# A change to a kernel

A Trainium2 kernel in raw Bass. Each change is traced through the code before it is run; then its result is given, and at the end why.

## The inputs

From the reference program:

~~~python
D_MODEL = 1024
BATCH = 1
SEQ = 128
DEPTH = 1
DEC_BATCH = 1
DEC_SEQ = 2048
PAST_LEN = 128
GRID_W = 64
D_MIX = D_MODEL
D_RNN = D_MIX // 2
D_HY = D_MIX - D_RNN
N_RNN_HEADS = 8
RNN_HEAD_DIM = D_RNN // N_RNN_HEADS
RG_CONV_W = 4
RG_C = 8.0
HY_CONV_W = 3
HY_ORDER = 2
HY_BANDS = 16
HY_EMB = 1 + 2 * HY_BANDS
HY_FH = 64
HY_DECAY_TARGET = 1e-2
HY_DECAY_PCT_SHORT = 0.3
HY_DECAY_PCT_LONG = 1.5
D_FF = ((8 * D_MODEL // 3 + 127) // 128) * 128
FFN_CONV_W = 3
D_IN = 2 * D_RNN + 3 * D_HY
N_MOD = 6
EPS = 1e-6
kernel_name = 'hymba_rglru_hyena_prefix_dit_step'
~~~

The reference program's inputs, by name, type and shape:

~~~text
x_prompt: float32 [1, 128, 1024]
x_sample: float32 [1, 2048, 1024]
state_rglru: float32 [1, 1, 2, 512]
c: float32 [1, 1024]
c_ctx: float32 [1024]
w_ada: float32 [1, 1024, 6144]
b_ada: float32 [1, 6144]
g_norm1: float32 [1, 1024]
g_norm2: float32 [1, 1024]
w_in: float32 [1, 1024, 2560]
rg_conv_w: float32 [1, 4, 512]
rg_conv_b: float32 [1, 512]
rg_gate_w: float32 [1, 2, 2, 8, 64, 64]
rg_gate_b: float32 [1, 2, 2, 512]
rg_a: float32 [1, 2, 512]
hy_conv_w: float32 [1, 3, 1536]
hy_conv_b: float32 [1, 1536]
hf_w1: float32 [1, 33, 64]
hf_b1: float32 [1, 64]
hf_w2: float32 [1, 64, 64]
hf_b2: float32 [1, 64]
hf_w3: float32 [1, 64, 2048]
hf_freq: float32 [1, 2, 64]
hy_bias: float32 [1, 2, 512]
g_rnn_out: float32 [1, 512]
g_hy_out: float32 [1, 512]
w_out: float32 [1, 1024, 1024]
w_up: float32 [1, 1024, 5632]
ffn_conv_w: float32 [1, 3, 3, 2816]
ffn_conv_b: float32 [1, 2816]
w_down: float32 [1, 2816, 1024]
g_final: float32 [1024]
~~~

## The kernel

This version passes the check below. Parts that the changes do not touch are left out, as marked.

~~~python
import math
from contextlib import ExitStack
import numpy as np
import concourse.bass as bass
from concourse import mybir
from concourse.alu_op_type import AluOpType as ALU
F32 = mybir.dt.float32
F32R = mybir.dt.float32r
ACT = mybir.ActivationFunctionType
P = 128
D_MODEL = 1024
KM = D_MODEL // P
# ... lines 13 to 17 left out
CT = D_RNN // P
D_FF = 2816
KF = D_FF // P
HY_BANDS = 16
HY_EMB = 1 + 2 * HY_BANDS
HY_FH = 64
# ... lines 24 to 28 left out
TILE_BLOCKS = [(0, 4), (4, 4), (8, 4), (12, 3), (15, 2)]
TOKEN_BLOCKS = [(first * P, count * P) for first, count in TILE_BLOCKS]
NB = len(TOKEN_BLOCKS)
CTX_AT = SEQ_LAT
TT = T // P
POS_LAT, POS_CTX = 2 * SEQ_LAT, 2 * SEQ_CTX
POS = POS_LAT + POS_CTX
POS_HALF = POS // 2
# ... lines 37 to 46 left out
LAT, CTX = 0, 1
# ... lines 48 to 52 left out
UNITS = ([(kind, n) for ct in range(CT) for kind, n in (("x", ct), ("y", ct), ("h", 2 * ct), ("h", 2 * ct + 1))]
         + [("h", n) for n in range(2 * CT, 3 * CT)])
PAD_AT_LAT, PAD_AT_CTX = 2, 2 + SEQ_LAT + 3
# ... lines 56 to 69 left out
def weight_buffers(sb, sem, zero, tag):
    return {
# ... lines 72 to 77 left out
        "ready": sem(f"{tag}_w_ready"),
        "block_done": sem(f"{tag}_block_done"),
    }
def weight_split(nc, pool, wb, n, u, first=False, free=None):
# ... lines 82 to 86 left out
    nc.gpsimd.tensor_tensor(wb["lo"][:, u], wb["whole"][:], wb["hi"][:, u].bitcast(F32),
                            ALU.subtract).then_inc(wb["ready"], 1)
ADA_CHUNKS, MLP_SLOTS = ADA_EARLY // 512, 4
HOME_AFTER = 4 * CT + 2
LAST_PARTS = [(2, [(0, 1000, 0)]), (4, [(1000, 1880, 1000)]),
# ... lines 92 to 98 left out
def in_proj(nc, sem, d, keep):
    with ExitStack() as ctx:
        def sb(name, shape, dt=F32):
            return ctx.enter_context(nc.sbuf_tensor(name, shape, dt))
# ... lines 103 to 113 left out
        work = sb("softplus_work", [P, 6, 2 * CT])
# ... lines 115 to 170 left out
        squared, mean_ready, root_ready, rstd_ready, row_scaled, turned, value_ready, hi_ready, lo_ready = (
# ... lines 172 to 193 left out
        with nc.Block() as block:
            @block.sync
            def _(sp):
# ... lines 197 to 206 left out
                def load_row(t):
                    if t >= 8:
                        before = next(b for b, (first, count) in enumerate(TILE_BLOCKS) if t - 8 < first + count)
                        sp.wait_ge(turned, KM * before + KM)
# ... lines 211 to 216 left out
                for half in range(2):
                    at = half * HY_FH
                    to, of = slice(at, at + HY_FH), slice(half * POS_HALF, half * POS_HALF + POS_HALF)
                    sp.dma_start(w1[at:at + HY_EMB, to], d["mlp_w1"]).then_inc(mlp_loaded, 16)
                    sp.dma_start(w2[to, to], d["mlp_w2"]).then_inc(mlp_loaded, 16)
# ... lines 222 to 229 left out
                sp.wait_ge(wb["ready"], 1)
# ... lines 231 to 243 left out
                for n in range(N_IN):
# ... lines 245 to 251 left out
                    if n + 2 < N_IN:
                        sp.wait_ge(wb["ready"], n + 2)
# ... lines 254 to 256 left out
                    if n == HOME_AFTER:
# ... lines 258 to 261 left out
                        for way in range(2):
                            half = slice(way * HY_FH, way * HY_FH + HY_FH)
                            to, of = by_position(keep["hidden"][half]), by_position(d["hidden"])
                            sp.dma_start(to[:, 0:32, half], of[:, 0:32, half]).then_inc(home_loaded, 16)
                            sp.dma_start(to[:, 32 + way], of[:, 32 + way]).then_inc(home_loaded, 16)
# ... lines 267 to 273 left out
                early = LAST_PARTS[-2][1][0][1]
                sp.dma_start(d["pre"][pre_slot(*UNITS[N_IN - 1])][:, :early], result[:, :early]).then_inc(parts_stored, 16)
                sp.wait_ge(result_ready, stores_before(N_IN))
                sp.dma_start(d["pre"][pre_slot(*UNITS[N_IN - 1])][:, early:], result[:, early:]).then_inc(result_stored, 16)
# ... lines 278 to 283 left out
            def _(act):
                def evict(n):
                    kind, _ = UNITS[n]
                    if kind == "y":
                        if stores_before(n):
                            act.wait_ge(result_stored, 16 * stores_before(n))
                        for b, (s, w) in enumerate(TOKEN_BLOCKS):
                            act.wait_ge(wb["block_done"], n * NB + b + 1)
                            nc.scalar.activation(result[:, s:s + w], banks[:, b, :w],
                                                 ACT.Gelu_apprx_tanh).then_inc(bank_free, 1)
                        act.wait_ge(bank_free, n * NB + NB)
                        act.sem_inc(result_ready, 1)
                        return
                    if stores_before(n):
                        act.wait_ge(result_ready, stores_before(n))
                    if x_before(n):
                        act.wait_ge(x_ready, x_before(n))
                    for b, (s, w) in enumerate(TOKEN_BLOCKS):
                        act.wait_ge(wb["block_done"], n * NB + b + 1)
                        for at, width, m in segments(s, w):
                            to = at + (PAD_AT_LAT if m == LAT else PAD_AT_CTX - CTX_AT)
                            last = nc.scalar.activation(padded[:, to:to + width], banks[:, b, at - s:at - s + width],
                                                        ACT.Copy)
                        last.then_inc(bank_free, 1)
                def gates(ct, direction):
# ... lines 309 to 314 left out
                    for gate in range(2):
                        at = gb0 + (2 * direction + gate) * CT + ct
                        for b, (s, w) in enumerate(TOKEN_BLOCKS):
                            n = gate_number(ct, direction, gate, b)
                            act.wait_ge(gate_mm, n + 1)
                            if gate == 0:
                                to = root[:, s:s + w]
                            elif direction == 0:
                                to = gated_x[:, s:s + w]
                            else:
                                to = gate_i[:, b % 2, :w]
# ... lines 326 to 377 left out
                def evict_first(i):
# ... lines 379 to 385 left out
                    for at, width, m in segments(s, w):
                        to = at + (PAD_AT_LAT if m == LAT else PAD_AT_CTX - CTX_AT)
# ... lines 388 to 393 left out
                nc.scalar.activation(work[:, 1, :], work[:, 0, :], ACT.Exp).then_inc(act_done, 1)
# ... lines 395 to 431 left out
                act.wait_ge(lo_ready, KM * NB)
# ... lines 433 to 442 left out
            def _(dve):
                own = Steps(dve, tap_done)
                def convolve_last(n):
                    kind, tile = UNITS[n]
# ... lines 447 to 468 left out
                def convolve(n):
                    kind, tile = UNITS[n]
# ... lines 471 to 477 left out
                    for tap in range(first_tap, 4):
# ... lines 479 to 495 left out
                        else:
                            last.then_inc(x_ready if kind == "x" else result_ready, 1)
# ... lines 498 to 555 left out
                def build_pick():
                    for group in range(4):
                        at = ident[:, COND_COLS * group:COND_COLS * group + 2]
                        if group:
                            dve.wait_ge(pick_ready, group)
# ... lines 561 to 584 left out
                def mean(b):
# ... lines 586 to 588 left out
                    nc.vector.tensor_scalar(at, at, 1.0 / D_MODEL, EPS, ALU.mult, ALU.add).then_inc(mean_ready, 1)
# ... lines 590 to 597 left out
                def value(b, k):
# ... lines 599 to 602 left out
                    if n >= 4:
                        dve.wait_ge(lo_ready, n - 3)
# ... lines 605 to 610 left out
                def low(b, k):
                    n = KM * b + k
                    dve.wait_ge(hi_ready, n + 1)
                    nc.vector.tensor_tensor(in_block(xl_first, xl_rest, b, k), by_tile(values(n), b),
                                            in_block(xh_first, xh_rest, b, k).bitcast(F32),
                                            ALU.subtract).then_inc(lo_ready, 1)
# ... lines 617 to 664 left out
            def _(pool):
# ... lines 666 to 696 left out
                pool.wait_ge(wb["ready"], N_IN)
                for n, part in enumerate((upper[:, :33, :HY_FH], upper[:, 32, HY_FH:], lower[:, :32, HY_FH:], lower[:, 33])):
                    nc.gpsimd.memset(part, 0.0).then_inc(filled, 1)
                    pool.wait_ge(filled, FILLED["act_c"] + n + 1)
            @block.tensor
            def _(pe):
                def chunk(c):
# ... lines 704 to 706 left out
                    for k in range(KM):
                        group = k % 4
# ... lines 709 to 749 left out
                def first_product(i, k):
                    u, b = FIRST_UNITS[i]
                    if k == 0:
                        pe.wait_ge(wb["ready"], u + 1)
# ... lines 754 to 759 left out
                    pe.wait_ge(lo_ready, KM * b + k + 1)
                    product(banks[:, i % NB], b, u, [k])
                def unit(n):
                    pe.wait_ge(wb["ready"], n + 1)
# ... lines 764 to 835 left out
CONV_CHAIN = CONV_FIRST + CONV_MIDDLE + CONV_LAST
FILTER_CHAIN = FILTER_FIRST + FILTER_SECOND
# ... lines 838 to 861 left out
def eighths(t, j, apart):
    order = "p (h a b) -> p h a b" if apart else "p (a h b) -> p h a b"
    return t[:, :SEQ_LAT].rearrange(order, h=2, b=32)[:, :, :, 8 * j:8 * j + 8]
def hyena(nc, sem, d, keep, finished):
    with ExitStack() as ctx:
        def sb(name, shape, dt=F32):
            return ctx.enter_context(nc.sbuf_tensor(name, shape, dt))
# ... lines 869 to 909 left out
        def each_turn(engine, batch, both=True):
# ... lines 911 to 916 left out
            for turn in range(2 * CT):
                ct, order = divmod(turn, 2)
                for stage, j in (FIRST_TURN if turn == 0 else BOTH if turn < 2 * CT - 1 else SEND_FIRST + ONLY_CONV):
                    batch(stage, j, ct, order, turn, turn + 1)
        def sends_before(stage, j, turn, f_turn):
            return (f_turn if stage == "f_first" else turn) * 2 + j // 4
        with nc.Block() as block:
            @block.sync
            def _(sp):
# ... lines 926 to 930 left out
                def load_gates(ct, order):
                    sp.dma_start(gates[:], d["pre"][ct + (1 + order) * CT]).then_inc(gates_loaded, 16)
# ... lines 933 to 937 left out
                def batch(stage, j, ct, order, turn, f_turn):
# ... lines 939 to 953 left out
                    elif stage == "bulk_first" and turn:
                        wait_for_turn(turn - 1)
                        if order == 0:
                            store_z(ct - 1)
                        load_gates(ct, order)
                    elif stage == "bulk_last" and ct + 1 < CT:
                        if order == 1:
# ... lines 961 to 974 left out
            def _(pe):
                def batch(stage, j, ct, order, turn, f_turn):
                    if (stage, j) in CONV_CHAIN:
                        at = CONV_CHAIN.index((stage, j))
                        bank = conv_bank[:, at % 4, :]
                        if at >= 4:
                            before, jb = CONV_CHAIN[at - 4]
                            pe.wait_ge(biased if before == "back2" else out[before], turn * BATCHES[before] + jb + 1)
                        elif turn:
                            pe.wait_ge(biased, turn * 4 - 3 + at)
                    elif (stage, j) in FILTER_CHAIN:
                        at = FILTER_CHAIN.index((stage, j))
                        bank = filter_bank[:, at % 3]
                        before, jb = FILTER_CHAIN[at - 3 if at >= 3 else 21 + at]
                        if at >= 3:
                            pe.wait_ge(out[before], f_turn * 8 + (jb + 1))
                            if before == "f_second":
                                pe.wait_ge(re_ready, f_turn * 9 + (jb + 2))
                        elif turn is not None:
                            pe.wait_ge(out[before], f_turn * 8 + (jb - 7))
                            if before == "f_second":
                                pe.wait_ge(re_ready, f_turn * 9 + (jb - 7))
                    four = lambda t: t.rearrange("p (q c) -> p q c", q=4)
                    if stage == "turn_rows":
                        if order == 0:
# ... lines 1000 to 1002 left out
                        for q in range(4):
                            last = pe.transpose(four(bank)[:, q], (v, z)[order][:, 4 * j + q:SEQ_LAT:16], ident[:])
# ... lines 1005 to 1036 left out
                    elif stage == "taps":
                        if j == 0 and f_ct(order, turn, ct):
                            pe.wait_ge(w3_loaded, f_ct(order, turn, ct) * 16)
                        for q in range(4):
                            rt = 4 * j + q
                            last = pe.matmul(four(bank)[:, q], hidden[:, rt * P:rt * P + P],
                                             w3[:, f_order(order, turn)], start=True, stop=True)
# ... lines 1044 to 1055 left out
                    elif stage == "ctx_turn":
                        if order == 0:
# ... lines 1058 to 1061 left out
                        last = pe.transpose(ctx_bank[:, 0, :P], (v, z)[order][:, CTX_AT:T], ident[:])
                    elif stage == "ctx_forward":
                        pe.wait_ge(out["ctx_turn"], turn + 1)
                        pe.wait_ge(out["ctx_taps"], taps_done(turn))
                        for part in range(2):
                            last = pe.matmul(ctx_bank[:, 0, P * part:P * part + P], ctx_fwd[:, 0, part], ctx_rows[:],
                                             start=True, stop=True)
                    elif stage == "ctx_back":
# ... lines 1070 to 1072 left out
                        for part in range(2):
                            last = pe.matmul(ctx_bank[:, 1, :P], ctx_y[:, part], ctx_inv[:, part],
                                             start=(part == 0), stop=(part == 1))
                    elif stage == "ctx_taps":
                        if turn is not None:
                            pe.wait_ge(out["ctx_turn"], turn + 1)
                        for half in range(2):
                            last = pe.matmul(ctx_bank[:, 1, P * half:P * half + P],
                                             hidden[:, POS_LAT + half * P:POS_LAT + half * P + P],
                                             w3[:, f_order(order, turn)], start=True, stop=True)
                    elif stage == "ctx_filter":
# ... lines 1084 to 1088 left out
                        for part in range(2):
                            for half in range(2):
                                last = pe.matmul(ctx_bank[:, 0, P * part:P * part + P], ctx_fwd[:, half, part],
                                                 ctx_taps[:, half], start=(half == 0), stop=(half == 1))
                    elif stage == "ada":
# ... lines 1094 to 1098 left out
                        for k in range(KM):
                            group = k % 4
                            q = slice(COND_COLS * group, COND_COLS * group + COND_COLS)
# ... lines 1102 to 1111 left out
            def _(act):
                def batch(stage, j, ct, order, turn, f_turn):
# ... lines 1114 to 1140 left out
                    elif stage == "second":
# ... lines 1142 to 1146 left out
                        to = swapped[:, j % 2].rearrange("p q c -> p (q c)")
                        nc.scalar.activation(to[0:64], bank[64:128], ACT.Copy)
                        nc.scalar.activation(to[64:128], bank[0:64], ACT.Copy).then_inc(swap_ready, 1)
# ... lines 1150 to 1153 left out
                    elif stage == "f_second":
                        act.wait_ge(mm[stage], f_turn * 8 + j + 1)
                        to = f_re[:, 4 * j:4 * j + 4].rearrange("p q c -> p (q c)")
                        nc.scalar.activation(to[0:64], filtered[0:64], ACT.Copy)
                        last = nc.scalar.activation(to[64:128], filtered[0:64], ACT.Copy).then_inc(re_ready, 1)
# ... lines 1159 to 1187 left out
            def _(pool):
# ... lines 1189 to 1191 left out
                def batch(stage, j, ct, order, turn, f_turn):
# ... lines 1193 to 1198 left out
                    elif stage == "back2":
# ... lines 1200 to 1204 left out
                        nc.gpsimd.tensor_tensor(eighths(z, j, order == 0),
# ... lines 1206 to 1209 left out
            def _(dve):
                def batch(stage, j, ct, order, turn, f_turn):
# ... lines 1212 to 1214 left out
                    bias = params[:, bass.ds(ct + (hb0 + order * CT), 1)]
# ... lines 1216 to 1226 left out
                    elif stage == "back2":
# ... lines 1228 to 1230 left out
                        nc.vector.scalar_tensor_tensor(
                            out=gated[:, j % 2].rearrange("p (m b) -> p m b", b=8),
                            in0=(v, z)[order][:, :SEQ_LAT].rearrange("p (m b) -> p m b", b=32)[:, :, 8 * j:8 * j + 8], scalar=bias,
                            in1=bank.rearrange("p (b m) -> p m b", b=8), op0=ALU.mult, op1=ALU.add).then_inc(biased, 1)
                    elif stage == "taps":
                        if j == 0 and f_ct(order, turn, ct):
                            dve.wait_ge(decay_loaded, f_ct(order, turn, ct) * 16)
# ... lines 1238 to 1242 left out
                    elif stage == "f_second":
# ... lines 1244 to 1246 left out
                        to = flat4(f_im[:, 4 * j:4 * j + 4])
                        nc.vector.tensor_copy(to[64:128], filtered[64:128])
                        last = nc.vector.tensor_scalar(to[0:64], filtered[64:128], -1.0, None, ALU.mult)
# ... lines 1250 to 1262 left out
                    elif stage == "ctx_forward":
                        dve.wait_ge(mm[stage], turn + 1)
                        u_re, u_im = ctx_bank[:, 0, 0:P], ctx_bank[:, 0, P:2 * P]
                        for part, (p, q, op) in enumerate(((0, 1, ALU.subtract), (1, 2, ALU.add))):
                            done = turn * 4 + 2 * part
                            nc.vector.tensor_tensor(ctx_y[:, part], u_re, ctx_f[:, p], ALU.mult)
                            nc.vector.tensor_tensor(ctx_tmp[:, part], u_im, ctx_f[:, q], ALU.mult).then_inc(ctx_step, 1)
                            dve.wait_ge(ctx_step, done + 1)
                            last = nc.vector.tensor_tensor(ctx_y[:, part], ctx_y[:, part], ctx_tmp[:, part], op)
# ... lines 1272 to 1274 left out
                    elif stage == "ctx_back":
                        dve.wait_ge(mm[stage], turn + 1)
                        dve.wait_ge(gates_loaded, turn * 16 + 16)
                        nc.vector.scalar_tensor_tensor(out=ctx_tmp[:, 0], in0=(v, z)[order][:, CTX_AT:], scalar=bias,
# ... lines 1279 to 1299 left out
def f_order(order, turn):
    return 0 if turn is None else 1 - order
def f_ct(order, turn, ct):
    return 0 if turn is None else ct + order
# ... lines 1304 to 1306 left out
UP_BLOCKS = [(0, 4), (4, 4), (8, 4), (12, 3), (15, 2)]
def spread_columns(pe, bank, column, ident, tiles):
    for n in range(tiles):
        last = pe.matmul(bank[:, n * P:n * P + P], column(n).broadcast_to([P, P]), ident[:], start=True, stop=True)
    return last
DOWN_ORDER = [TT - 1] + list(range(TT - 1))
# ... lines 1313 to 1327 stand in the diff
        m["h"] = sb("down_h", [P, 3, DOWN_WIDE])
        m["hh"], m["hl"] = sb("down_h_hi", [P, 2, DOWN_WIDE], F32R), sb("down_h_lo", [P, 2, DOWN_WIDE], F32R)
        m["gated"] = sb("down_gated", [P, 512])
# ... lines 1331 to 1346 stand in the diff
    column, gate, gain, h, hh, hl, gated = (memory[q] for q in ("column", "gate", "gain", "h", "hh", "hl", "gated"))
    banks = up["banks"]
    w_loaded = [sem(f"down_w_loaded{slot}") for slot in range(3)]
    h_loaded = [sem(f"down_h_loaded{slot}") for slot in range(3)]
    x_loaded = [sem(f"down_x_loaded{slot}") for slot in range(4)]
    stored = [sem(f"y_stored{slot}") for slot in range(4)]
    w_hi, w_ready, h_hi, h_ready, k_done, tile_done, half_done, sum_ready = (sem("down_" + q) for q in (
        "w_hi", "w_ready", "h_hi", "h_ready", "k_done", "tile_done", "half_done", "sum_ready"))
    gate_loaded, gain_loaded, gate_done, added, squared, mean_ready, root_ready, rstd_ready, result_ready = (
        sem("down_" + q) for q in ("gate_loaded", "gain_loaded", "gate_done", "added", "squared", "mean_ready",
                                   "root_ready", "rstd_ready", "result_ready"))
    steps = [(g, k) for g in range(len(DOWN_GROUPS)) for k in range(KF)]
    work = [down_work(g) for g in range(len(DOWN_GROUPS))]
    LAST = TT - 1
    def x(slot):
# ... lines 1362 to 1369 stand in the diff
        first, count = DOWN_ORDER[DOWN_GROUPS[g][0]], len(DOWN_GROUPS[g])
        if g == 0:
            return [(0, (TT - 1) * P, P), (P, 0, 2 * P)]
        return [(0, first * P, count * P)]
    def width(g):
        return len(DOWN_GROUPS[g]) * P
    def h_count(slot, n):
        return 16 * sum(len(tokens(steps[i][0])) for i in range(slot, n + 1, 3))
    def wait_for_step(engine, n):
        g, k = steps[n]
        if k == KF - 1:
            engine.wait_ge(tile_done, DOWN_GROUPS[g][-1] + 1)
        else:
            engine.wait_ge(k_done, n + 1 - g)
# ... lines 1384 to 1400 stand in the diff
            sp.dma_start(x(i % 4), d["x1"][DOWN_ORDER[i]]).then_inc(x_loaded[i % 4], 16)
        def load_gate(m):
            sp.dma_start(gate[:], d["gate_rows"][m].unsqueeze(0).broadcast_to([P, D_MODEL])).then_inc(gate_loaded, 16)
# ... lines 1404 to 1418 stand in the diff
        sp.wait_ge(up["gate_rows_stored"], 32)
# ... lines 1420 to 1435 stand in the diff
            if k in work[g]["store"]:
                store(work[g]["store"][k])
            if k in work[g]["load"]:
                load_x(work[g]["load"][k])
        for half in range(2):
            cols = slice(512 * half, 512 * half + 512)
# ... lines 1442 to 1445 left out
    def tensor(pe):
        def tile(n, at):
            g, k = steps[n]
            i = DOWN_GROUPS[g][at]
            if k == 0:
                if i == 0:
                    pe.wait_ge(up["gate_out"], KF * NB + 2)
                elif i < 4:
                    pe.wait_ge(up["factor_free"], (KF - 1) * NB + 2 * i - 1)
                else:
                    pe.wait_ge(gate_done, 2 * (i - 4) + 2)
                if i >= 6 and i % 3 == 0:
                    pe.wait_ge(squared, i - 3)
            for half in range(2):
                cols = slice(512 * half, 512 * half + 512)
                for j, (v, part) in enumerate(((hh, 0), (hh, 1), (hl, 0))):
                    last = pe.matmul(bank(i, half), v[:, n % 2, at * P:at * P + P], weights(k, part)[:, cols],
                                     start=(k == 0 and j == 0), stop=(k == KF - 1 and j == 2))
                if i == LAST and k == KF - 1 and half == 0:
                    last.then_inc(half_done, 1)
            if k == KF - 1:
                last.then_inc(tile_done, 1)
            elif at == len(DOWN_GROUPS[g]) - 1:
                last.then_inc(k_done, 1)
# ... lines 1470 to 1489 stand in the diff
            act.wait_ge(up["block_done"], 2 * KF * NB)
        if k == W_LAST:
            act.wait_ge(up["h_stored"], 16 * (KF + 1))
        nc.scalar.activation(weights(k, 0), x(k % 3), ACT.Copy).then_inc(w_hi, 1)
    def h_high(act, n):
        g = steps[n][0]
        act.wait_ge(h_loaded[n % 3], h_count(n % 3, n))
        if n >= 2:
            wait_for_step(act, n - 2)
        nc.scalar.activation(hh[:, n % 2, :width(g)], h[:, n % 3, :width(g)], ACT.Copy).then_inc(h_hi, 1)
    def scalar(act):
        def square(i):
            act.wait_ge(added, 2 * (3 * (i // 3) + 3) if i < DOWN_GROUPS[-2][0] else 2 * i + 2)
            if i:
                act.wait_ge(result_ready, i)
            nc.scalar.activation(spare(i), x(i % 4), ACT.Square, accum_out=column[:, 0:1]).then_inc(squared, 1)
        def root(i):
            act.wait_ge(mean_ready, i + 1)
            nc.scalar.activation(column[:, 0:1], column[:, 0:1], ACT.Sqrt).then_inc(root_ready, 1)
        for k in range(2, KF):
            split_w(act, k)
            h_high(act, k)
        for n in range(KF, len(steps)):
            g, k = steps[n]
            h_high(act, n)
            if k in work[g]["square"]:
                square(work[g]["square"][k])
            if k in work[g]["root"]:
                root(work[g]["root"][k])
        for half in range(2):
# ... lines 1520 to 1523 left out
            nc.scalar.activation(bank(LAST + 1, half), x(LAST % 4)[:, cols], ACT.Square,
                                 accum_out=column[:, half:half + 1]).then_inc(squared, 1)
        root(LAST)
    def low_part(engine, ready, n):
        w = width(steps[n][0])
        ready.wait_ge(h_hi, n + 1)
        engine.tensor_tensor(hl[:, n % 2, :w], h[:, n % 3, :w], hh[:, n % 2, :w].bitcast(F32),
                             ALU.subtract).then_inc(h_ready, 1)
    def gpsimd_early(pool):
        for k in range(2):
            pool.wait_ge(w_hi, k + 1)
            nc.gpsimd.tensor_tensor(weights(k, 1), x(k % 3), weights(k, 0).bitcast(F32), ALU.subtract).then_inc(w_ready, 1)
            low_part(nc.gpsimd, pool, k)
    def vector(dve):
        def split_w(k):
            dve.wait_ge(w_hi, k + 1)
            if k == 2:
                dve.wait_ge(w_ready, k)
            nc.vector.tensor_tensor(weights(k, 1), x(k % 3), weights(k, 0).bitcast(F32), ALU.subtract).then_inc(w_ready, 1)
        def evict(i):
            if i < LAST:
                dve.wait_ge(tile_done, i + 1)
            if i < 2:
                dve.wait_ge(gate_loaded, 16 * (i + 1))
            dve.wait_ge(x_loaded[i % 4], 16 * (i // 4 + 1))
            for half in range(2):
                cols = slice(512 * half, 512 * half + 512)
                if i or half:
                    dve.wait_ge(added, 2 * i + half)
                if i == LAST:
                    dve.wait_ge((half_done, tile_done)[half], (1, i + 1)[half])
                nc.vector.tensor_tensor(gated[:], bank(i, half), gate[:, cols], ALU.mult).then_inc(gate_done, 1)
                dve.wait_ge(gate_done, 2 * i + half + 1)
                nc.vector.tensor_tensor(x(i % 4)[:, cols], x(i % 4)[:, cols], gated[:], ALU.add).then_inc(added, 1)
        def mean(i):
            dve.wait_ge(squared, i + 1)
            nc.vector.tensor_scalar(column[:, 0:1], column[:, 0:1], 1.0 / D_MODEL, EPS, ALU.mult, ALU.add)\
              .then_inc(mean_ready, 1)
        def reciprocal(i):
            dve.wait_ge(root_ready, i + 1)
            nc.vector.reciprocal(column[:, 0:1], column[:, 0:1]).then_inc(rstd_ready, 1)
            dve.wait_ge(rstd_ready, i + 1)
        def scale(i):
            reciprocal(i)
            if i == 0:
                dve.wait_ge(gain_loaded, 16)
            nc.vector.scalar_tensor_tensor(out=x(i % 4), in0=x(i % 4), scalar=column[:, 0:1], in1=gain[:],
                                           op0=ALU.mult, op1=ALU.mult).then_inc(result_ready, 1)
        for k in range(2, KF):
            split_w(k)
# ... lines 1574 to 1579 stand in the diff
            if k in work[g]["evict"]:
                evict(work[g]["evict"][k])
            if k in work[g]["mean"]:
                mean(work[g]["mean"][k])
            if k in work[g]["scale"]:
                scale(work[g]["scale"][k])
        evict(LAST)
        dve.wait_ge(squared, LAST + 2)
        nc.vector.tensor_tensor(column[:, 0:1], column[:, 0:1], column[:, 1:2], ALU.add).then_inc(sum_ready, 1)
        dve.wait_ge(sum_ready, 1)
        mean(LAST)
        reciprocal(LAST)
        for half in range(2):
# ... lines 1593 to 1599 stand in the diff
    memory = down_memory(nc)
    with ExitStack() as ctx:
        def sb(name, shape, dt=F32):
            return ctx.enter_context(nc.sbuf_tensor(name, shape, dt))
        row = D_MODEL
        xh_first, xl_first = (sb(q + "_first", [P, DIRECT, KM, P], F32R) for q in ("xh2", "xl2"))
# ... lines 1606 to 1612 left out
        wb = weight_buffers(sb, sem, keep["zero"], "up")
# ... lines 1614 to 1640 left out
        x_stored = [sem(f"x1_stored{u}") for u in range(3)]
# ... lines 1642 to 1646 left out
        hi_ready, lo_ready = sem("up_x_hi_ready"), sem("up_x_lo_ready")
        gate_rows_stored = sem("gate_rows_stored")
        line_filled, grid_filled, tap_done = sem("line_filled"), sem("grid_filled"), sem("up_tap_done")
        gate_out, factor_free, conv_ready, gelu_ready, h_ready, h_stored = (
            sem("up_" + q) for q in ("gate_out", "factor_free", "conv_ready", "gelu_ready", "h_ready", "h_stored"))
# ... lines 1652 to 1673 left out
        down = ffn_down(nc, down_sem, d, keep, memory, {
            "banks": banks, "h": h[:], "lo_ready": lo_ready, "x_stored": x_stored, "h_ready": h_ready, "h_stored": h_stored,
            "block_done": wb["block_done"], "gate_out": gate_out, "factor_free": factor_free,
            "gate_rows_stored": gate_rows_stored})
        with nc.Block() as block:
            @block.sync
            def _(sp):
                def load_w(k):
                    if k >= 2:
                        sp.wait_ge(out_w_ready, k - 1)
                    sp.dma_start(w_whole[:, k % 2], d["w_out"][k]).then_inc(out_w_loaded[k % 2], 16)
# ... lines 1685 to 1690 left out
                def load_x(t):
                    if t >= 3:
                        sp.wait_ge(x_scaled, t - 2)
                        sp.wait_ge(x_stored[t % 3], 16 * (t // 3))
                    sp.dma_start(x[:, t % 3], d["x_rows"][t]).then_inc(x_loaded[t % 3], 16)
                def store_x(t):
                    sp.wait_ge(added, t + 1)
                    sp.dma_start(d["x1"][t], x[:, t % 3]).then_inc(x_stored[t % 3], 16)
# ... lines 1699 to 1706 left out
                def load_xn(t):
                    n = t - DIRECT
                    if n >= 4:
                        sp.wait_ge(hi_ready, t - 3)
                        sp.wait_ge(lo_ready, t - 3)
                    elif n % 2:
                        s = 14 + n // 2
                        sp.wait_ge(x_scaled, s + 1)
                        sp.wait_ge(x_stored[s % 3], 16 * (s // 3 + 1))
# ... lines 1716 to 1719 left out
                load_w(0)
                load_o(0)
                load_w(1)
                load_o(1)
                for k in range(2, KM):
                    load_w(k)
                    if k < 5:
                        load_x(k - 2)
                for t in range(TT + 1):
# ... lines 1729 to 1742 left out
                                         mod[:, GATE2:GATE2 + KM, m],
                                         allow_slow_non_contiguous=True).then_inc(gate_rows_stored, 16)
                    if t == 8:
                        sp.dma_start(wb["whole"][:], d["w_up"][0]).then_inc(wb["loaded"], 16)
                    if t == 11:
                        sp.wait_ge(wb["ready"], 1)
# ... lines 1749 to 1760 stand in the diff
                def split_w(k):
                    act.wait_ge(out_w_loaded[k % 2], 16 * (k // 2 + 1))
                    nc.scalar.activation(w_hi[:, k], w_whole[:, k % 2], ACT.Copy,
                                         scale=params[:, go0 + k:go0 + k + 1]).then_inc(out_w_hi, 1)
                def split_o(t):
                    if t < TT:
# ... lines 1767 to 1796 left out
                def lower(t):
# ... lines 1798 to 1801 left out
                    elif t >= 4:
                        act.wait_ge(lo_ready, t - 3)
# ... lines 1804 to 1817 left out
                def tile(f, early=None):
                    for b in range(NB):
                        act.wait_ge(wb["block_done"], block_count(f, GATE, b))
                        start = UP_BLOCKS[b][0] * P
                        for at, width, m in block_parts(b):
                            bank = factor_bank[:, 1] if isinstance(f, int) and f == b == 0 else gate_bank[:, b % 2]
                            source = bank[:, at - start:at - start + width]
                            if m == LAT:
                                y = at // GRID_W + 1
                                last = nc.scalar.activation(grid[:, y:y + width // GRID_W, 1:1 + GRID_W],
                                                            source.rearrange("p (y x) -> p y x", x=GRID_W), ACT.Copy)
# ... lines 1829 to 1836 stand in the diff
                split_o(0)
                for k in range(1, KM):
                    split_w(k)
                    if k == 3:
                        root_o(0)
                act.wait_ge(gate_spread, 2)
# ... lines 1843 to 1867 left out
                with act.Fori(1, KF - 1) as f:
                    tile(f)
                tile(KF - 1, down["scalar_early"])
                down["scalar"](act)
            @block.gpsimd
            def _(pool):
# ... lines 1874 to 1901 left out
                with pool.Fori(2, KF) as pair:
                    for u in range(2):
                        weight_split(nc, pool, wb, pair * 2 + u, u)
                down["gpsimd_early"](pool)
            @block.tensor
            def _(pe):
# ... lines 1908 to 1924 left out
                def accumulate(t, which_half, n):
                    a = 4 * t + 2 * which_half + n
                    if a >= 5:
                        before, i = divmod(a - 5, 4)
                        if i < 2:
                            pe.wait_ge(r_out, 2 * before + i + 1)
                        else:
                            pe.wait_ge(h_out, 2 * before + i - 1)
# ... lines 1933 to 1935 left out
                    for k in range(4 * which_half, 4 * which_half + 4):
                        if t == 0:
                            pe.wait_ge(out_w_ready, k + 1)
                        for j, (left, right) in enumerate(((oh, w_hi), (oh, w_lo), (ol, w_hi))):
# ... lines 1940 to 1942 left out
                def product(out, b, u):
# ... lines 1944 to 1946 left out
                    for k in range(KM):
                        for j, (weight, value, rest) in enumerate(parts):
# ... lines 1949 to 1972 left out
                pe.wait_ge(wb["ready"], 2)
                for unit, b in FIRST_BLOCKS:
                    pe.wait_ge(lo_ready, sum(UP_BLOCKS[b]))
# ... lines 1976 to 1990 left out
                with pe.Fori(1, KF) as f:
                    pe.wait_ge(wb["ready"], f * 2 + 1)
                    gates(f, 0)
                    pe.wait_ge(wb["ready"], f * 2 + 2)
# ... lines 1995 to 1997 left out
                down["tensor"](pe)
            @block.vector
            def _(dve):
                def split_w(k):
                    dve.wait_ge(out_w_hi, k + 1)
                    nc.vector.scalar_tensor_tensor(out=w_lo[:, k], in0=w_whole[:, k % 2],
                                                   scalar=params[:, go0 + k:go0 + k + 1], in1=w_hi[:, k].bitcast(F32),
                                                   op0=ALU.mult, op1=ALU.subtract).then_inc(out_w_ready, 1)
                def mean_o(t):
                    if t < TT:
                        at = columns_o[:, t % 2]
                        dve.wait_ge(o_summed, t + 1)
                        nc.vector.tensor_scalar(at, sums, 2.0 / D_MODEL, EPS, ALU.mult, ALU.add).then_inc(o_mean, 1)
# ... lines 2011 to 2015 left out
                def rstd_x(t):
                    dve.wait_ge(x_squared, t + 1)
                    nc.vector.tensor_scalar(columns_x[:], columns_x[:], 1.0 / D_MODEL, EPS, ALU.mult, ALU.add)\
# ... lines 2019 to 2046 left out
                def low(t):
                    dve.wait_ge(hi_ready, t + 1)
                    nc.vector.tensor_tensor(in_tile(xl_first, xl_rest, t), normed(t),
                                            in_tile(xh_first, xh_rest, t).bitcast(F32),
                                            ALU.subtract).then_inc(lo_ready, 1)
# ... lines 2052 to 2054 left out
                for k in range(KM):
                    split_w(k)
# ... lines 2057 to 2079 left out
                dve.sem_inc(h_stored, 16)
                def tile(f):
                    own = Steps(dve, tap_done, f * (len(taps) - 1))
                    dve.wait_ge(gate_out, f * NB + (2 + NB))
                    dve.wait_ge(h_stored, f * 16 + 16)
                    for n, (dy, dx) in enumerate(taps):
                        weight = params[:, bass.ds(f + (fw0 + n * KF), 1)]
                        y = h[:, :SEQ_LAT].rearrange("p (y x) -> p y x", x=GRID_W)
                        window = grid[:, dy:dy + GRID_H, dx:dx + GRID_W]
                        if n == 0:
                            last = nc.vector.tensor_scalar(y, window, weight, params[:, bass.ds(f + fb0, 1)],
                                                           ALU.mult, ALU.add)
                        else:
                            last = nc.vector.scalar_tensor_tensor(out=y, in0=window, scalar=weight, in1=y,
                                                                  op0=ALU.mult, op1=ALU.add)
                        if dy == 1:
                            y, window = h[:, CTX_AT:], line[:, dx:dx + SEQ_CTX]
                            if dx == 0:
                                last = nc.vector.tensor_scalar(y, window, weight, params[:, bass.ds(f + fb0, 1)],
                                                               ALU.mult, ALU.add)
                            else:
                                last = nc.vector.scalar_tensor_tensor(out=y, in0=window, scalar=weight, in1=y,
                                                                      op0=ALU.mult, op1=ALU.add)
                        if n < len(taps) - 1:
                            own.done(last)
                            own.wait()
                        else:
                            last.then_inc(conv_ready, 1)
                    dve.wait_ge(gelu_ready, f + 1)
                    for b in reversed(range(NB)):
                        s, w = UP_BLOCKS[b][0] * P, UP_BLOCKS[b][1] * P
                        dve.wait_ge(wb["block_done"], block_count(f, FACTOR, b))
                        nc.vector.tensor_tensor(h[:, s:s + w], h[:, s:s + w], factor_bank[:, b, :w],
                                                ALU.mult).then_inc(factor_free, 1)
                    dve.wait_ge(factor_free, f * NB + NB)
                    dve.sem_inc(h_ready, 1)
                tile(0)
                with dve.Fori(1, KF) as f:
                    tile(f)
                down["vector"](dve)
# ... lines 2120 to 2128 left out
    first, filter_first = np.zeros((2, 32, 2, 32, 2, 2)), np.zeros((64, 2, 32, 2, 2))
# ... lines 2130 to 2192 left out
def build(nc, d):
    with ExitStack() as ctx:
# ... lines 2195 to 2200 left out
        keep = {name: ctx.enter_context(nc.sbuf_tensor(name, shape, F32)) for name, shape in (
# ... lines 2202 to 2205 left out
        keep["filled"] = ctx.enter_context(nc.semaphore("filled"))
        home_life = ExitStack()
        for name, shape in (("home", [P, 2 * POS]), ("w3", [P, 2, P]), ("f_first_t", [P, P])):
            keep[name] = home_life.enter_context(nc.sbuf_tensor(name, shape, F32))
# ... lines 2210 to 2227 left out
def units(w, order=None):
    k, n = w.shape
    u = w.reshape(k // P, P, n // P, P).transpose(2, 1, 0, 3)
    return np.ascontiguousarray(u if order is None else u[order])
def layout(x_prompt, x_sample, state_rglru, c, c_ctx, w_ada, b_ada, g_norm1, g_norm2, w_in, rg_conv_w, rg_conv_b,
           rg_gate_w, rg_gate_b, rg_a, hy_conv_w, hy_conv_b, hf_w1, hf_b1, hf_w2, hf_b2, hf_w3, hf_freq, hy_bias,
           g_rnn_out, g_hy_out, w_out, w_up, ffn_conv_w, ffn_conv_b, w_down, g_final):
    f32 = np.float32
    first_column = {"x": 0, "y": CT, "h": 2 * CT}
    order_in = [first_column[kind] + n for kind, n in UNITS]
# ... lines 2238 to 2248 left out
    first, filter_first, second, back1, back2 = latent_tables()
    ctx_forward, ctx_back = context_tables()
    feats, decay = filter_tables()
    up = units(w_up[0])
# ... lines 2253 to 2288 left out
~~~

## The check

Each version is built for the chip and then run in the instruction-level simulator with its race detector on. The run must end, and the outputs must be finite and agree with the reference within bounds. A version can fail by a data race, a semaphore race, a deadlock, NaN or inf, wrong values, a read of memory that it has not written, or a refusal by the build. The simulator fills memory that was never written with NaN and refuses most reads of bytes that still belong to an earlier tile.

## Change 1, to the kernel above

~~~diff
--- before.py
+++ after.py
@@ -1313,15 +1313,16 @@
 DOWN_GROUPS = [range(s, s + 3) for s in range(0, TT - 2, 3)] + [range(TT - 2, TT - 1), range(TT - 1, TT)]
 DOWN_WIDE = 3 * P
 W_EARLY, W_LAST = 2, KF - 6
+EARLY_HIDDEN = 3
 def down_memory(nc):
     with ExitStack() as ctx:
         def sb(name, shape, dt=F32):
             return ctx.enter_context(nc.sbuf_tensor(name, shape, dt))
-        m = {"w_last": sb("down_w_last", [P, KF - W_LAST, 2, D_MODEL], F32R), "column": sb("down_column", [P, 2])}
+        m = {"w_last": sb("down_w_last", [P, 2, KF - W_LAST, D_MODEL], F32R), "column": sb("down_column", [P, 2])}
         sb("down_gap", [P, 462])
         m["x_three"] = sb("down_x", [P, 3, D_MODEL])
-        m["w_early"] = sb("down_w_early", [P, W_EARLY, 2, D_MODEL], F32R)
-        m["w_mid"] = sb("down_w", [P, W_LAST - W_EARLY, 2, D_MODEL], F32R)
+        m["w_early"] = sb("down_w_early", [P, 2, W_EARLY, D_MODEL], F32R)
+        m["w_mid"] = sb("down_w", [P, 2, W_LAST - W_EARLY, D_MODEL], F32R)
         m["gate"], m["gain"] = sb("down_gate", [P, D_MODEL]), sb("down_gain", [P, D_MODEL])
         m["x_fourth"] = sb("down_x_fourth", [P, D_MODEL])
         sb("down_gap_high", [P, 16])
@@ -1331,16 +1332,18 @@
     return m
 def down_work(g):
     kinds = ("evict", "square", "mean", "root", "scale", "store", "load")
+    first = {KF - 1: DOWN_GROUPS[g][0]} if len(DOWN_GROUPS[g]) == 3 else {}
     if g == 0:
-        return {kind: {} for kind in kinds}
+        return {kind: first if kind == "evict" else {} for kind in kinds}
     before = DOWN_GROUPS[g - 1]
     if len(DOWN_GROUPS[g]) == 3:
-        at = ((0, 1, 2), (3, 4, 5), (3, 4, 5), (3, 4, 5), (3, 4, 5), (6, 8, 10), (11, 13, 15))
+        at = ((0, 1), (3, 4, 5), (3, 4, 5), (3, 4, 5), (3, 4, 5), (6, 8, 10), (11, 13, 15))
     elif len(before) == 3:
-        at = ((0, 3, 6), (8, 12, 16), (9, 13, 17), (10, 14, 18), (11, 15, 19), (14, 18, 21), (19,))
+        at = ((0, 3), (8, 12, 16), (9, 13, 17), (10, 14, 18), (11, 15, 19), (14, 18, 21), (19,))
     else:
         at = ((1,), (3,), (4,), (5,), (6,), (9,), ())
     work = {kind: dict(zip(steps, before)) for kind, steps in zip(kinds, at)}
+    work["evict"] = dict(zip(at[0], before[-len(at[0]):])) | first
     work["load"] = {k: before[0] + 4 + n for n, k in enumerate(at[-1]) if before[0] + 4 + n < TT}
     return work
 def ffn_down(nc, sem, d, keep, memory, up):
@@ -1362,8 +1365,8 @@
         return memory["x_three"][:, slot] if slot < 3 else memory["x_fourth"][:]
     def weights(k, part):
         if k < W_EARLY:
-            return memory["w_early"][:, k, part]
-        return memory["w_mid"][:, k - W_EARLY, part] if k < W_LAST else memory["w_last"][:, k - W_LAST, part]
+            return memory["w_early"][:, part, k]
+        return memory["w_mid"][:, part, k - W_EARLY] if k < W_LAST else memory["w_last"][:, part, k - W_LAST]
     def bank(i, half):
         return banks[:, 2 * (3 - i % 4) + half]
     def tokens(g):
@@ -1384,17 +1387,25 @@
     def spare(i):
         pair = 3 - (3 * (i // 3) + 2) % 4
         return banks.rearrange("p (s n) c -> p s (n c)", n=2)[:, pair]
+    def load_h(sp, n):
+        g, k = steps[n]
+        if n >= 3:
+            sp.wait_ge(h_ready, n - 2)
+        for to, at, w in tokens(g):
+            sp.dma_start(h[:, n % 3, to:to + w], d["hidden_ff"][k][:, at:at + w]).then_inc(h_loaded[n % 3], 16)
+    def load_w(sp, k):
+        if k >= 3:
+            sp.wait_ge(w_ready, k - 2)
+        sp.dma_start(x(k % 3), d["w_down"][k]).then_inc(w_loaded[k % 3], 16)
+    def sync_early(sp):
+        sp.wait_ge(up["lo_ready"], TT)
+        for u in range(3):
+            sp.wait_ge(up["x_stored"][u], 16 * len(range(u, TT, 3)))
+        sp.wait_ge(up["h_stored"], 16 * (EARLY_HIDDEN + 1))
+        for k in range(3):
+            load_w(sp, k)
+            load_h(sp, k)
     def sync(sp):
-        def load_h(n):
-            g, k = steps[n]
-            if n >= 3:
-                sp.wait_ge(h_ready, n - 2)
-            for to, at, w in tokens(g):
-                sp.dma_start(h[:, n % 3, to:to + w], d["hidden_ff"][k][:, at:at + w]).then_inc(h_loaded[n % 3], 16)
-        def load_w(k):
-            if k >= 3:
-                sp.wait_ge(w_ready, k - 2)
-            sp.dma_start(x(k % 3), d["w_down"][k]).then_inc(w_loaded[k % 3], 16)
         def load_x(i):
             if i >= 4:
                 sp.wait_ge(stored[i % 4], 16 * (i // 4))
@@ -1404,15 +1415,9 @@
         def store(i):
             sp.wait_ge(result_ready, i + 1)
             sp.dma_start(d["y"][DOWN_ORDER[i]], x(i % 4)).then_inc(stored[i % 4], 16)
-        sp.wait_ge(up["lo_ready"], TT)
-        for u in range(3):
-            sp.wait_ge(up["x_stored"][u], 16 * len(range(u, TT, 3)))
-        for k in range(3):
-            load_w(k)
-            load_h(k)
         for k in range(3, 5):
-            load_w(k)
-            load_h(k)
+            load_w(sp, k)
+            load_h(sp, k)
         sp.wait_ge(up["h_ready"], KF)
         sp.dma_start(d["hidden_ff"][KF - 1], up["h"]).then_inc(up["h_stored"], 16)
         sp.wait_ge(up["block_done"], 2 * KF * NB)
@@ -1420,16 +1425,16 @@
         load_gate(CTX)
         sp.dma_start(gain[:], d["g_final"].unsqueeze(0).broadcast_to([P, D_MODEL])).then_inc(gain_loaded, 16)
         for k in range(5, KF):
-            load_w(k)
+            load_w(sp, k)
             if k == KF - 1:
                 sp.wait_ge(up["h_stored"], 16 * (KF + 1))
-            load_h(k)
+            load_h(sp, k)
         sp.wait_ge(w_ready, KF)
         for i in range(4):
             load_x(i)
         for n in range(KF, len(steps)):
             g, k = steps[n]
-            load_h(n)
+            load_h(sp, n)
             if (g, k) == (1, 1):
                 sp.wait_ge(gate_done, 2)
                 load_gate(LAT)
@@ -1470,20 +1475,19 @@
         def ready(n):
             pe.wait_ge(w_ready, steps[n][1] + 1)
             pe.wait_ge(h_ready, n + 1)
-        for n in range(2):
-            ready(n)
-            tile(n, 0)
-        for n in range(2):
-            for at in range(1, 3):
-                tile(n, at)
-        for n in range(2, len(steps)):
-            ready(n)
-            for at in range(len(DOWN_GROUPS[steps[n][0]])):
-                tile(n, at)
-    def scalar_early(act):
-        for k in range(2):
-            split_w(act, k)
-            h_high(act, k)
+        for g, group in enumerate(DOWN_GROUPS):
+            order = [(k, at) for k in range(KF) for at in range(len(group))]
+            if g == 0:
+                order[:6] = [(0, 0), (1, 0), (0, 1), (0, 2), (1, 1), (1, 2)]
+            if len(group) == 3:
+                order[-6:] = [(KF - 2, 0), (KF - 1, 0), (KF - 2, 1), (KF - 2, 2), (KF - 1, 1), (KF - 1, 2)]
+            for k, at in order:
+                if at == 0:
+                    ready(g * KF + k)
+                tile(g * KF + k, at)
+    def scalar_early(act, k):
+        split_w(act, k)
+        h_high(act, k)
     def split_w(act, k):
         act.wait_ge(w_loaded[k % 3], 16 * (k // 3 + 1))
         if k == W_EARLY:
@@ -1574,6 +1578,7 @@
             if k == 2:
                 dve.wait_ge(h_ready, k)
             low_part(nc.vector, dve, k)
+        evict(0)
         for n in range(KF, len(steps)):
             g, k = steps[n]
             low_part(nc.vector, dve, n)
@@ -1593,7 +1598,7 @@
             cols = slice(512 * half, 512 * half + 512)
             nc.vector.scalar_tensor_tensor(out=x(LAST % 4)[:, cols], in0=x(LAST % 4)[:, cols], scalar=column[:, 0:1],
                                            in1=gain[:, cols], op0=ALU.mult, op1=ALU.mult).then_inc(result_ready, 1)
-    return {"sync": sync, "tensor": tensor, "scalar_early": scalar_early, "scalar": scalar,
+    return {"sync_early": sync_early, "sync": sync, "tensor": tensor, "scalar_early": scalar_early, "scalar": scalar,
             "gpsimd_early": gpsimd_early, "vector": vector}
 def out_and_up(nc, sem, d, keep, finished, down_sem):
     pitch = GRID_W + 2
@@ -1749,12 +1754,17 @@
                         sp.dma_start(wb["whole"][:], d["w_up"][1]).then_inc(wb["loaded"], 16)
                 for t in range(DIRECT + 4, KEPT):
                     load_xn(t)
-                with sp.Fori(1, KF) as f:
+                def tile(f):
                     for u in range(2):
                         sp.wait_ge(wb["ready"], f * 2 + u)
                         sp.dma_start(wb["whole"][:], d["w_up"][f * 2 + u]).then_inc(wb["loaded"], 16)
                     sp.wait_ge(h_ready, f)
                     sp.dma_start(d["hidden_ff"][f - 1], h[:]).then_inc(h_stored, 16)
+                with sp.Fori(1, EARLY_HIDDEN + 1) as f:
+                    tile(f)
+                down["sync_early"](sp)
+                with sp.Fori(EARLY_HIDDEN + 1, KF) as f:
+                    tile(f)
                 down["sync"](sp)
             @block.scalar
             def _(act):
@@ -1829,8 +1839,8 @@
                             else:
                                 last = nc.scalar.activation(line[:, 1:1 + SEQ_CTX], source, ACT.Copy)
                         last.then_inc(gate_out, 1)
-                    if early:
-                        early(act)
+                        if early and b < W_EARLY:
+                            early(act, b)
                     act.wait_ge(conv_ready, f + 1)
                     nc.scalar.activation(h[:], h[:], ACT.Gelu_apprx_tanh).then_inc(gelu_ready, 1)
                 split_w(0)
~~~

### Trace

1. Hunks in order.
 - `down_memory`: `w_last`, `w_early` and `w_mid` swap their part and k dimensions. `EARLY_HIDDEN = 3` is new.
 - `down_work`: the first tile of a three-tile group is evicted at its own group's k = KF-1. The later `evict` keys change.
 - `weights`: indices follow the new shapes.
 - `load_h` and `load_w` take `sp`. `sync_early` is split out and waits `h_stored` for 64.
 - `tensor`: the PE order is rewritten per group, and its last six tiles are permuted.
 - `scalar_early(act, k)` does one step.
 - `vector`: `evict(0)` stands before the second loop.
 - `out_and_up` sync: the loop is cut after f = 3, with `sync_early` between the parts.
 - ACT `tile`: `early(act, b)` runs inside the block loop for b < 2.

2. Constants. `UP_BLOCKS` ends at tile 17, so TT = 17. D_FF = 2816 gives KF = 22, so W_LAST = 16. Groups are 0-2, 3-5, 6-8, 9-11, 12-14, then 15 and 16, and LAST = 16. The swapped shapes hold the same bytes: `w_last` 6·2·4 KiB, `w_early` 16 KiB, `w_mid` 112 KiB. `weights(k, part)` still gives [P, 1024], e.g. k = 15 is `w_mid[:, part, 13]`, the last index. No space grows.

3. Does `sync_early` read stored hidden tiles? `dve.sem_inc(h_stored, 16)` gives 16, and trips f = 1, 2, 3 store hidden 0, 1, 2, so the total is 64 = 16·(3+1). Nothing more has been issued by then, because the next store is later on the same queue. Store f waits `h_ready` f, whose DVE tile waited `h_stored` f·16, so two stores never share the count in flight. The 64 means all three landed. `load_h` for k = 0, 1, 2 reads exactly those. k = 3, 4 are loaded after the second loop, whose last trip waits `h_ready` 21. DVE tile(20) waited `h_stored` 336, which covers stores 0 to 19.

4. Can `sync_early` hang? `lo_ready` TT, `x_stored` and the three stores come from work that precedes DVE tile 2, which trip 3 already needed. `load_w` and `load_h` with k < 3 wait for nothing. The second loop covers f = 4 to 21, so every w_up load and store is still made once.

5. Do the earlier DMAs overwrite live bytes? `down_memory` closes its stack, so its addresses alias `out_and_up` buffers; the full map is left out. Everything before the loops is finished: `h_ready` 3 follows ACT, PE and DVE work of tile 2, and the `lo_ready`/`x_stored` waits are kept. Loop buffers (xh, xl, `wb`, `grid`, `line`, `h`) are used at f = 21 just as at f = 4. The former loads were issued while tile 21 was still to run, with only `h_ready` 21 waited, so their targets could not hold such a buffer. The printed waits show no clash.

6. Does ACT now write too soon? `split_w(0)` and `h_high(0)` run after gate block 0 of tile 21 rather than block 4. What becomes dead between those points is the gate slot of `wb`, not a 16 KiB run; the factor slot and xh/xl were live at the former point too. `hh` slots 0 and 1 are new writes with no earlier reader in this phase. The inputs are ordered by `w_loaded` and `h_loaded`, where `h_count(0, 0)` = 32 for two token runs. The new `w_early` order makes hi 0-8 KiB, so 4-8 KiB passes from Pool to ACT. Which up buffer lies there is left out; no printed line makes it live.

7. `w_mid` and `w_last`. k = 2 still waits `block_done` 2·KF·NB, and k = 16 still waits `h_stored` 16·(KF+1). Part 1 waits `w_hi`, and DVE reaches it only after its own tile(21). The permutation stays inside each guarded buffer.

8. PE order. Group 0 starts (0,0),(1,0),(0,1),(0,2),(1,1),(1,2), as before. Its end is (20,0),(21,0),(20,1),(20,2),(21,1),(21,2). Each k appears once with each tile, and every tile sees k = 20 before 21, so `start` and `stop` stay right. `k_done` for k = 20 comes at (20,2), after all readers of that `hh` slot. `tile_done` rises at (21,0),(21,1),(21,2), giving 1, 2, 3 in tile order. `ready(21)` needs `h_ready` 22, and `h_high(21)` waits only for step 19. No cycle.

9. `evict(0)`. It follows `low_part(21)` and waits `tile_done` 1, `gate_loaded` 16 and `x_loaded[0]` 16. Sync reaches `load_x(0)` after `w_ready` 22, which the preceding `split_w(21)` gives. PE (21,0) needs nothing later from DVE. This closes.

10. `evict(1)` now sits at n = 22 and waits `gate_loaded` 32. Sync issues that gate load at n = 23, after `load_h(23)`. Is that circular? `load_h(23)` waits `h_ready` 21, already met, then `gate_done` 2 comes from `evict(0)`. The load proceeds without DVE passing n = 22. It overwrites `gate` after both of its reads are complete.

11. Remaining evicts. g = 1: {0:1, 1:2, 21:3}; g = 2: {0:4, 1:5, 21:6}; g = 4 ends with 12; g = 5: {0:13, 3:14}; g = 6: {1:15}; then LAST. Each occurs once, in order. At n = 43 `low_part(43)` precedes `evict(3)`, so PE (43,0) can finish. x slots: tile 6 is loaded at g = 1, k = 15, after tile 2's store at k = 10. Tile 12 is loaded in g = 3 and evicted in g = 4.

12. PSUM. Tile 3 uses banks 0-1, and its eviction runs while PE writes tiles 4 and 5 in banks 6-7 and 4-5. The PSUM page of the Trainium skill forbids two engines in one bank and quadrant at a time; these banks differ. Tile 4 waits `gate_done` 2, tile 7 waits 8, tile 16 waits 26, which is `evict(12)`. Squares of group 0 write banks 2-3 after `added` 6, and tile 6 waits `squared` 3. For group 4, `added` 30 includes `evict(14)` at k = 3, before the square at k = 8. `gated` is protected by the `added` waits.

13. Weighing: no certain fault appears. The riskiest new access is the ACT write of `w_early` and `hh` during gate blocks of tile 21, together with the loads from trip 4 on. The printed `lo_ready` and `x_stored` waits, the f = 3 `h_ready` and the continued life of loop buffers close it, apart from the unseen address map. The forecast is a pass.

Verdict before the run: it passes the check (chance of passing: 81 in 100).

### Result

The version passed the check. It also gave the right result on a Trainium2 chip.

## Why change 1 passed

A near version deadlocked:

~~~text
DeadlockException: Deadlock detected!
simulate(): machine quiescent with 29 timeline(s) still parked — deadlock:
  core 0 I-11813: parked on SemWait { wait: SyncWait { sync_type: semaphore, id: 111, ant_name: Some("down_gate_done"), wait_mode: sem_ge_imm, wait_value: Some(2), wait_reg: None }, receive_overhead_ns: 0 }
  core 0 I-12833: parked on SemWait { wait: SyncWait { sync_type: semaphore, id: 132, ant_name: Some("down_h_loaded0"), wait_mode: sem_ge_imm, wait_value: Some(272), wait_reg: None }, receive_overhead_ns: 4 }
[cut]
~~~

From that version to this one:

~~~diff
--- before.py
+++ after.py
@@ -1579,4 +1579,5 @@
                 dve.wait_ge(h_ready, k)
             low_part(nc.vector, dve, k)
+        evict(0)
         for n in range(KF, len(steps)):
             g, k = steps[n]
~~~

The easiest break was the eviction of tile 0. `down_work` places it at `{KF - 1: DOWN_GROUPS[g][0]}` of its own group. For g = 0 that is step 21, but the DVE loop that consults `work` begins at `range(KF, len(steps))`. The explicit `evict(0)` before that loop is therefore the only call that evicts tile 0.

It also feeds the gate exchange: its two `gate_done` increments release `sp.wait_ge(gate_done, 2)` at (1, 1), after which sync issues `load_gate(LAT)`.

The near version lacks only that line. Its DVE reaches `evict(1)` at step 22 and, by its printed waits, parks on `gate_loaded` 32, which sync would supply only after `gate_done` 2. The message shows a wait on `down_gate_done` for 2, the value that sync needs at (1, 1) and PE needs before tile 4; the printed line does not say which of the two it is. `down_h_loaded0` 272 fits ACT at step 24: eight slot-0 loads of group 0, two runs each, give 256, and `load_h(24)` would add 16, but sync is held at step 23. The deciding rule comes from the code: each tile's eviction must be issued on DVE, by a loop that reaches its step or by an explicit call, before a DVE wait that needs its increments, directly or through another engine.

The trace in hindsight. Steps 9 and 10 decided it: `evict(0)` can proceed, and "`gate_done` 2 comes from `evict(0)`" is what the near version lacks. Three wordings fail, harmlessly.

Step 4, "the three stores come from work that precedes DVE tile 2": the third store holds the output of tile 2 and is issued in trip 3 after `h_ready` 3, so it follows that tile; it still precedes `sync_early` on the same queue.

Step 5, "with only `h_ready` 21 waited": sync had also waited `wb["ready"]` 43, `lo_ready` 17 and `x_stored`.

Step 8, "waits only for step 19": `h_high(21)` also waits `h_loaded[0]` 256.

Steps 5, 6 and 13 leaned on the left-out address map. The pass settles, for this run, the doubts about earlier loads and ACT writes over aliased buffers. Step 13 ranked that above the `evict(0)` handshake, whose loss is the break a run shows.

To carry over. When per-step work is moved to an earlier group's last step, check that the loop that dispatches it covers that step, and follow the moved increments to the waits on other engines that need them.
